# A change to a kernel

A Trainium2 kernel in Tile. Each change is traced through the code before it is run; then its result is given, and at the end why.

## The inputs

From the reference program:

~~~python
D_MODEL = 1024
BATCH = 1
SEQ = 256
DEPTH = 2
GRID_W = 64
CTX_LEN = 256
N_EVEN = (DEPTH + 1) // 2
N_ODD = DEPTH // 2
D_FF = 4 * D_MODEL
N_MOD = 6
EPS = 1e-6
F32 = jnp.float32
MLA_HEADS = 8
MLA_NOPE = 64
MLA_ROPE = 32
MLA_V = 64
MLA_QK = MLA_NOPE + MLA_ROPE
MLA_Q_RANK = 3 * D_MODEL // 8
MLA_KV_RANK = D_MODEL // 4
ROPE_THETA = 10000.0
Q_BLOCK = 128
GLA_HEADS = 4
GLA_DK = 64
GLA_DV = 128
GLA_GATE_RANK = 16
GLA_GATE_NORM = 16.0
GLA_CHUNK = 64
GDN_HEADS = 8
GDN_DK = 64
GDN_DV = 128
GDN_CONV = 3
GDN_CHUNK = 64
EVEN_SPLITS = (MLA_Q_RANK, MLA_KV_RANK, MLA_ROPE,
               GLA_HEADS * GLA_DK, GLA_HEADS * GLA_DK, GLA_HEADS * GLA_DV, GLA_HEADS * GLA_DV,
               2 * GLA_GATE_RANK)
EVEN_IN = 2240
MIX_WIDTH = MLA_HEADS * MLA_V + GLA_HEADS * GLA_DV
GDN_QKV = 2 * GDN_HEADS * GDN_DK + GDN_HEADS * GDN_DV
ODD_SPLITS = (GDN_QKV, GDN_HEADS * GDN_DV, 2 * GDN_HEADS, 2 * GDN_HEADS)
ODD_IN = 3104
GDN_WIDTH = GDN_HEADS * GDN_DV
HEAD_DIM = 64
def setup_inputs(seed=0):
    out = dict(first_inputs(seed))
    for name, value in second_inputs(seed + 1).items():
        if name != "x":
            out[name + "_2"] = value
    return out
def setup_inputs(seed=0):
    import zlib
    import numpy as np
    out = dict(_drawn_inputs(seed))
    spreads = {}
    factors = {'mla_q_norm': 8.0,
     'mla_kv_norm': 6.1,
     'gla_gate_bias': 5.291,
     'gla_o_norm': 4.798,
     'gdn_o_norm': 3.016,
     'mem_norm_2': 4.318,
     'b_gate_r_2': 42.192,
     'b_gate_i_2': 8.0,
     'sinks_2': 11.147,
     'norm_kv_2': 8.0}
    for name, (base, spread) in spreads.items():
        noise = np.random.default_rng([zlib.crc32(name.encode()), seed]).standard_normal(out[name].shape)
        drawn = base * np.exp(spread * noise) if base else spread * noise
        out[name] = jnp.asarray(drawn.astype(out[name].dtype))
    for name, factor in factors.items():
        out[name] = (out[name] * factor).astype(out[name].dtype)
    return out
~~~

## The kernel

This version passes the check below. Parts that the changes do not touch are left out, as marked.

~~~python
import numpy as np
import concourse.bass as bass
import concourse.tile as tile
from concourse import mybir
F32 = mybir.dt.float32
F32R = mybir.dt.float32r
I32 = mybir.dt.int32
BF16 = mybir.dt.bfloat16
AF = mybir.ActivationFunctionType
ALU = mybir.AluOpType
AX = mybir.AxisListType
PSUM = bass.MemoryType.PSUM
# ... lines 13 to 92 left out
def make_consts():
# ... lines 94 to 96 left out
    inv = np.float32(10000.0) ** (-np.arange(0, 16, 2, dtype=np.float32) / np.float32(16))
# ... lines 98 to 106 left out
    same = (j // 64) == (i // 64)
# ... lines 108 to 156 left out
def host_arrays(i):
# ... lines 158 to 203 left out
    ar["gr"] = np.ascontiguousarray(cat([i["w_gate_r_2"][0], i["w_gate_i_2"][0]], 0).transpose(1, 0, 2).reshape(128, 1536))
# ... lines 205 to 212 left out
class Kern:
    def __init__(self, tc, aps, dump=None, stop=None):
        self.tc, self.nc, self.aps = tc, tc.nc, aps
        self.dump_cb, self.stop = dump, stop
        self.hold = []
        nc = tc.nc
        self.V, self.A, self.G, self.T, self.S = nc.vector, nc.scalar, nc.gpsimd, nc.tensor, nc.sync
    def dump(self, name, tiles):
        if self.dump_cb is not None:
            for i, t in enumerate(tiles):
                self.dump_cb(f"{name}_{i}", t)
# ... lines 224 to 233 left out
    def mm_ps(self):
        return self.pmm.tile([128, 512], F32, tag="mm", name="mm")
# ... lines 236 to 241 left out
    def units(self, n, name, dt=F32):
        return [self.unit(f"{name}{i}", dt) for i in range(n)]
# ... lines 244 to 247 left out
    def ftiles(self, n, name, R, dt=F32):
        if R == 512:
            return self.units(n, name, dt)
        us = self.units((n + 1) // 2, name, dt)
# ... lines 252 to 262 left out
        st = self.pwst.tile([128, 1024], F32, tag="wst", name="wst")[:, :cols]
        self.S.dma_start(st, ap)
        hi = self.pws.tile([128, 1024], F32R, tag="whi", name="whi")[:, :cols]
# ... lines 266 to 272 left out
        T = self.T
# ... lines 274 to 280 left out
        T = self.T
# ... lines 282 to 286 left out
    def side_by_side(self, ws, ks, ah, al, R):
        ks = range(ks) if isinstance(ks, int) else ks
        out = [self.mm_ps()[:, :R] for _ in ws]
        self.k_tiles(ws, ks, ah, al, out, True, True)
        return out
    def k_tiles(self, ws, ks, ah, al, out, first, last, paired=False):
        for n, k in enumerate(ks):
            for i, ((hi, lo), ps) in enumerate(zip(ws, out)):
# ... lines 295 to 299 left out
    def proj_tm(self, ap, ah, al, ntt, emit):
        ps = [self.mm_ps() for _ in range((ntt + 1) // 2)]
# ... lines 302 to 310 left out
        V = self.V
# ... lines 312 to 320 left out
    def rstd_cols(self, accs, n, R=256):
        nb = R // 128
        cp = self.sm_ps()
        for tb in range(nb):
            for i, a in enumerate(accs):
# ... lines 326 to 329 left out
    def bcast_rows(self, y):
        nb = y.shape[-1]
        bc = self.sm_ps()
        for tb in range(nb):
            self.T.matmul(bc[:, tb * 128:(tb + 1) * 128], lhsT=y[:, tb:tb + 1].to_broadcast([128, 128]),
                          rhs=self.ident, start=True, stop=True)
        return bc[:, :nb * 128]
# ... lines 337 to 343 left out
    def sq_accs(self, accs, src, f, eng, s=slice(0, 256)):
        if len(accs) == f // 7:
            accs.append(self.unit("acc"))
# ... lines 347 to 350 left out
    def body(self, es):
        tc, nc = self.tc, self.nc
        V, A, G, S = self.V, self.A, self.G, self.S
# ... lines 354 to 357 left out
        self.pu = pool("units", 43)
# ... lines 359 to 362 left out
        self.pmm = pool("pmm", 4, space=PSUM)
# ... lines 364 to 373 left out
        with tc.tile_pool(name="ada", bufs=2) as self.pada:
# ... lines 375 to 378 left out
            self.fillers = [self.ada_steps(0, range(16, 48 - 8), (0, 1), crow, [self.V])]
# ... lines 380 to 384 left out
            self.fillers = [self.ada_steps(0, range(48 - 8, 48), (0, 1), crow, [self.V]), self.ada_steps(1, range(16), (0, 1), crow, [self.V]), self.ada_steps(1, range(16, 48), (0,), crow, [self.V])]
            norm = self.mlp(0, None, None, 512, norm, (1, 1))
        self.dump("hL0", [h[:, f] for h in self.hs for f in range(8)])
# ... lines 388 to 393 left out
        self.fillers, self.sides = [self.memory_prep()], [self.memory_kv(l) for l in range(2)]
        acc = self.residual_out("dout", mix, 1, 2, 256, fills=2)
        self.drain(1)
# ... lines 397 to 400 left out
        self.dump("x1", [self.h[:, f] for f in range(8)])
# ... lines 402 to 404 left out
    def prep_c(self):
        A, S, aps = self.A, self.S, self.aps
        A.dma_start(self.vecs, aps["vecs"])
        row, one = self.units(4, "crow"), self.unit("one")
# ... lines 409 to 413 left out
        for n in range(4):
            ps, t = self.mm_ps(), self.tmp()
# ... lines 416 to 419 left out
    def ada_first(self, crow):
        V, A, T, S = self.V, self.A, self.T, self.S
        o = VEC_OFF["c"][0]
        cv = self.vecs[:, o:o + 16]
        t, col = self.small(32, "nwp")[:, :16], self.pc.tile([128, 8, 2], F32, name="cst")
        A.activation(t, cv, AF.Tanh, scale=0.5)
        V.scalar_tensor_tensor(t, t, 1.0, cv, ALU.add, ALU.mult)
        V.tensor_scalar(col, t.rearrange("p (b k) -> p k b", b=2), 0.5, None, ALU.mult)
        ps, pt = [self.mm_ps(), self.mm_ps()], "t" in 'kkkkhc.kkk.k.ttA.wttttttrrrrwT....' and self.mm_ps()
        rings = [{"s": self.pst, "w": self.pwst}[x] for x in 'sssswwww']
        rest = self.ada_steps(0, (12, 13, 14, 15), (0, 1), crow, [self.V, self.G], [{"s": self.pst, "w": self.pwst}[x] for x in 'ssssssss'])
        k = n = 0
        self.ready = []
        for c in 'kkkkhc.kkk.k.ttA.wttttttrrrrwT....':
            if c == "k":
                w = rings[k].tile([128, 1024], F32, tag="wst", name="adas")
                S.dma_start(w, self.aps["adas"][k])
                for i in range(2):
                    T.matmul(ps[i][0:2], lhsT=col[:, k], rhs=w[:, 512 * i:512 * i + 512], start=k == 0, stop=k == 7)
                k += 1
            elif c == "h":
                S.dma_start(self.h.rearrange("p t r -> p (t r)"), self.aps["xT"])
            elif c == "c":
                S.dma_start(self.hc.rearrange("p t r -> p (t r)"), self.aps["cT"])
            elif c == "r":
                next(rest)
            elif c == "w":
                self.ready.append(self.load_w(self.aps["ew"][len(self.ready)]))
            elif c == "t":
                w = self.unit("adat")
                S.dma_start(w, self.aps["adat"][n])
                T.matmul(pt[0:2], lhsT=col[:, n], rhs=w, start=n == 0, stop=n == 7)
# ... lines 452 to 455 left out
            elif c == "T":
                self.ada_cols([pt], self.mods[0][:, 4:8].unsqueeze(1), self.vec("adab0")[:, 4:8].unsqueeze(1))
            else:
                yield
    def ada_cols(self, ps, out, bias):
        n, cp = len(ps), self.sm_ps()
        for i, p in enumerate(ps):
# ... lines 463 to 469 left out
    def ada_steps(self, l, tiles, conds, crow, engs, rings=None):
        V, A, G = self.V, self.A, self.G
        for i, n in enumerate(tiles):
            w = (rings.pop(0) if rings else self.pwst).tile([128, 1024], F32, tag="wst", name="adaw")
# ... lines 474 to 484 left out
    def side(self, n):
        for _ in range(n):
            while self.sides:
                try:
                    next(self.sides[0])
# ... lines 490 to 492 left out
    def fill(self, n):
        for _ in range(n):
            while self.fillers:
                try:
                    next(self.fillers[0])
                    break
                except StopIteration:
                    self.fillers.pop(0)
    def by_turns(self, gens, turns):
        left = set(range(len(gens)))
        while left:
            for i in turns:
                if i in left:
                    try:
                        next(gens[i])
                        yield
                    except StopIteration:
                        left.discard(i)
    def drain(self, n):
        keep = len(self.fillers) - n
        while len(self.fillers) > max(keep, 0):
            self.fill(1)
    def mod(self, l, j):
        return self.mods[l][:, 8 * j:8 * j + 8, :]
    def memory_prep(self):
        memT = self.units(4, "memT")
# ... lines 519 to 523 left out
        self.mkT, self.mv = ([u.rearrange("p (t i) -> p t i", t=2) for u in self.units(2, n)] for n in ("mkT", "mv"))
# ... lines 525 to 533 left out
    def memory_kv(self, l):
        ah, al = self.mem
        mk, mv = self.aps[f"mk{l}"], self.aps[f"mv{l}"]
        for t in range(2):
            ps = self.mm_ps()[:, :256]
# ... lines 539 to 541 left out
        ps = self.mm_ps()
# ... lines 543 to 555 left out
    def norm_mod(self, n, l, accs, R, crow=None, sides=(0, 0, 0)):
        V, A = self.V, self.A
        if crow is not None:
            steps = self.ada_first(crow)
            next(steps)
            accs = self.sq_start()
            next(steps)
# ... lines 563 to 565 left out
        if crow is not None:
            next(steps)
        bc = self.bcast_rows(y)
# ... lines 569 to 572 left out
        def gains(fs):
            w = self.vec(f"n{n}_{l}")[:, fs].unsqueeze(2).to_broadcast([128, fs.stop - fs.start, nb])
# ... lines 575 to 578 left out
        for f in range(8):
            if crow is not None and (f == 0 or f > 3):
                next(steps)
                gains(slice(f, f + (1 if f else 4)))
            t = self.tmp(R)
            for b in range(nb):
                s = slice(256 * b, 256 * b + 256)
                V.tensor_tensor(t[:, s], self.hs[b][:, f], bc[:, s], ALU.mult)
                A.activation(t[:, s], t[:, s], AF.Identity, scale=g[:, f, b:b + 1], bias=sh[:, f, b:b + 1])
            self.split(t, ah[f], al[f])
        self.dump(f"ah{l}{n}", [t.bitcast(F32) for t in ah])
        self.dump(f"al{l}{n}", [t.bitcast(F32) for t in al])
        return ah, al
    def norm_halves(self, n, l, accs):
        V, A = self.V, self.A
        g = self.pc.tile([128, 8, 2], F32, name=f"gain{l}{n}")
        sh, sc = self.mod(l, 0 if n == 1 else 3), self.mod(l, 1 if n == 1 else 4)
        V.scalar_tensor_tensor(g, sc, 1.0, self.vec(f"n{n}_{l}").unsqueeze(2).to_broadcast([128, 8, 2]), ALU.add, ALU.mult)
        self.na = ah, al = self.units(8, "ah", F32R), self.units(8, "al", F32R)
        for b in (1, 0):
# ... lines 599 to 601 left out
            bc = self.bcast_rows(y)
            for f in range(8):
                t = self.tmp(256)
                V.tensor_tensor(t, self.hs[b][:, f], bc, ALU.mult)
# ... lines 606 to 608 left out
    def last_tiles(self, ws, kt, ah, al, emit, norm):
        ps = [self.mm_ps() for _ in ws]
        for b in (1, 0):
            s = slice(256 * b, 256 * b + 256)
            for i, w in enumerate(ws):
                self.gemm_fm(w, kt, [a[:, s] for a in ah], [a[:, s] for a in al], ps[i][:, s])
                emit(i + 8 - len(ws), b, ps[i])
                if b == 0 and i in (0, 1):
                    next(norm)
    def first_tiles(self, ws, norm):
        ah, al = self.na
        ps = [self.mm_ps() for _ in ws]
        for b in (1, 0):
# ... lines 622 to 629 left out
            for i, w in enumerate(ws):
                self.gemm_fm(w, 8, *a, ps[i][:, s])
                if i in (0, 1):
                    next(norm)
# ... lines 634 to 641 left out
    def residual_out(self, wname, mix, l, gate, R, cols=slice(0, 1024), norm=None, fills=0):
# ... lines 643 to 646 left out
        for f in range(4 if norm else 8):
            ps = self.mm_ps()[:, :R]
            self.gemm_fm(weights(f), k, *mix, ps)
            self.fill(fills)
# ... lines 651 to 654 left out
        self.dump(f"h_{wname}", [h[:, f] for h in self.hs for f in range(8)])
        return norm or accs
    def mlp(self, l, ah, al, R, norm=None, after=None, side_at=None):
        V, A, G = self.V, self.A, self.G
# ... lines 659 to 661 left out
        for q in range(4):
# ... lines 663 to 669 left out
            for f in range(8):
                if f < len(lead):
                    ps = lead[f]
                else:
                    ps = self.mm_ps()[:, :R]
                    self.gemm_fm(self.load_w(w1[8 * q + f]), 8, ah, al, ps)
                self.fill(int(f >= 1 * len(lead)) + int(R == 512 and q > 1) * (f % 4 == 0))
# ... lines 677 to 683 left out
            for f in range(4 if q == 3 and after else 8):
# ... lines 685 to 688 left out
                else:
                    ps = self.mm_ps()[:, :R]
                    self.gemm_fm(self.load_w(w2[8 * q + f]), 8, hh, hl, ps)
                if q < 3:
                    self.fill(1)
                self.add_residual(ps, f, gt, bs, accs, G if f < 6 else V)
        if after:
            self.drain(3)
# ... lines 697 to 700 left out
    def even_mixer(self, ah, al):
        V, A, G, T, S = self.V, self.A, self.G, self.T, self.S
# ... lines 703 to 706 left out
        ckh, ckl = self.units(2, "ckh", F32R), self.units(2, "ckl", F32R)
        cqh, cql = self.units(3, "cqh", F32R), self.units(3, "cql", F32R)
        kg = self.unit("kg")
        gq, gk, gv, gs = self.units(2, "gq"), self.units(2, "gk"), self.units(4, "gv"), self.units(4, "gs")
        lead = self.side_by_side(self.ready, 8, ah, al, 512)
        for t in range(14):
            if t == 10:
                for c in range(2):
                    self.proj_tm(self.aps["ewv"][2 * c:2 * c + 2], ah, al, 4,
                                 lambda tt, ps: A.copy(gv[tt][:, c * 256:c * 256 + 256], ps))
                    self.fill(3)
            if t < len(lead):
                ps = lead[t]
            else:
                ps = self.mm_ps()
                self.gemm_fm(self.load_w(ew[t]), 8, ah, al, ps)
                self.fill(1 + t % 2)
# ... lines 724 to 726 left out
            elif t < 5:
                self.split_scaled(ps, self.vec("qn")[:, t - 2:t - 1], cqh[t - 2], cql[t - 2])
# ... lines 729 to 741 left out
        ada, self.fillers = self.fillers[0], [gla]
# ... lines 743 to 745 left out
        for _ in gla:
# ... lines 747 to 749 left out
        for _ in ada:
            pass
        for _ in out:
# ... lines 753 to 760 left out
    def mla(self, ada, ck, cq, kg, acc_kv, acc_q, mh, ml):
        V, A, G, T, S = self.V, self.A, self.G, self.T, self.S
# ... lines 763 to 768 left out
        kr = self.unit("kr")
# ... lines 770 to 779 left out
        def project(g):
            qc, kc = self.units(4, "qc"), self.units(4, "kc")
# ... lines 782 to 837 left out
        def transposes(h):
            p = work.pop(h)
            pts = [None] * 3
            for n in (2, 0, 1):
                pt = self.sm_ps()
                for b in range(4):
                    kt, qt = 2 * n + b // 2, b % 2
                    src = p[qt][:, kt * 128:kt * 128 + 128] if n < 2 else p[2][:, qt * 256 + (kt - 4) * 128:qt * 256 + (kt - 4) * 128 + 128]
                    T.transpose(pt[:, b * 128:b * 128 + 128], src, self.ident)
                pts[n] = self.xunit("pT")
                A.copy(pts[n], pt) if n < 2 else V.tensor_copy(pts[n], pt)
# ... lines 849 to 859 left out
        for i in range(10):
# ... lines 861 to 870 left out
            if i % 2 == 0 and i > 0:
                po = outputs(i - 2)
                mh.append(self.unit("mh", F32R))
                ml.append(self.unit("ml", F32R))
                self.split(po, mh[-1], ml[-1])
            for _ in range(int('1111112111'[i])):
                next(ada, None)
            self.fill(int('0001211101'[i]))
    def gla(self, kg, gup, gq, gk, gv, gs, mh, ml):
        V, A, G, T, S = self.V, self.A, self.G, self.T, self.S
# ... lines 881 to 888 left out
        for d in range(2):
            for j in range(2):
                ps = self.mm_ps()
# ... lines 892 to 905 left out
        def states(j):
            qd, ki, st = qds[j], kis[j], sts[j]
            for d in range(2):
# ... lines 909 to 918 left out
                qdt = self.units(2, "qd")
# ... lines 920 to 932 left out
                pt = self.sm_ps()
                for blk in range(4):
                    T.transpose(pt[:, blk * 128:blk * 128 + 128], ke[:, blk * 128:blk * 128 + 128], self.ident)
                keT = self.units(2, "keT")
                for n in range(2):
                    G.memset(keT[n][64 - n * 64:128 - n * 64], 0.0)
                    A.copy(keT[n][n * 64:n * 64 + 64], pt[n * 64:n * 64 + 64])
                Sst = self.units(2, "Sst")
# ... lines 941 to 955 left out
                qd.append(qdt)
                ki.append(kit)
                st.append({c: Ss[n - 1] for n, c in enumerate(order) if n > 0})
                yield
        def outputs(j):
            qd, ki, st = qds[j], kis[j], sts[j]
            aa = []
            for hh in range(2):
                ad = []
                for d in range(2):
                    pa = self.mm_ps()
# ... lines 967 to 972 left out
                    ad.append(a)
                G.tensor_tensor(ad[0], ad[0], ad[1], ALU.add)
                aa.append(ad[0])
            yield
            x = self.small(32, "nwx")[:, :8]
            on = self.units(2, "on")
            for half in range(2):
                po = self.mm_ps()
# ... lines 981 to 1000 left out
            for hh in range(2):
                pt = self.sm_ps()
                for blk in range(4):
                    T.transpose(pt[:, blk * 128:blk * 128 + 128], on[blk // 2][:, ((blk % 2) * 2 + hh) * 128:((blk % 2) * 2 + hh) * 128 + 128], self.ident)
                t = self.tmp()
                V.scalar_tensor_tensor(t, pt, half_on, gs[2 * j + hh], ALU.mult, ALU.mult)
                mh.append(self.unit("mh", F32R))
                ml.append(self.unit("ml", F32R))
                self.split(t, mh[-1], ml[-1])
            yield
        parts = {"0": states(0), "1": states(1), "a": outputs(0), "b": outputs(1)}
        for c in '0000a111a1babb':
            next(parts[c])
            yield
    def odd_mixer(self, norm):
        V, A, G, T, S = self.V, self.A, self.G, self.T, self.S
        dw, pc = self.aps["dw"], self.pc
        def proj(t, R, lo_eng=None):
            if t < len(lead):
                return lead[t]
            ps = self.mm_ps()[:, :R]
# ... lines 1022 to 1044 left out
        def l2_bc(y, p, nb):
            bc, yb = self.sm_ps(), self.tmp(nb * 128)
            A.copy(yb.rearrange("p (n i) -> p n i", i=64), y[:, 2 * p * nb:2 * (p + 1) * nb].unsqueeze(2).to_broadcast([128, 2 * nb, 64]))
            for blk in range(nb):
                s = slice(blk * 128, blk * 128 + 128)
                T.matmul(bc[:, s], lhsT=yb[:, s], rhs=self.ident, start=True, stop=True)
            return bc[:, :nb * 128]
# ... lines 1052 to 1072 left out
        self.dump("Rw", [Rw])
        Rm = self.units(2, "Rm")
# ... lines 1075 to 1099 left out
        selh = self.units(2, "selh")
# ... lines 1101 to 1104 left out
        Vt = [self.units(4, f"Vt{g}") for g in range(2)]
        def values():
            def tiles(p, vT):
                for g in (1, 0):
                    pt = self.sm_ps()
                    for cl in range(4):
                        T.transpose(pt[:, cl * 128:cl * 128 + 128], vT[g][:, cl * 128:cl * 128 + 128], self.ident)
                    A.activation(Vt[g][p], pt, AF.Copy, scale=0.5)
            last = None
            for p in range(4):
                vT = self.units(2, "vT")
# ... lines 1116 to 1124 left out
        value_steps = values()
        kr = self.units(4, "kr")
        kps = self.sm_ps()
        for p in range(5):
            if p < 4:
                conv(proj(1 + p, 512, G if 'VVVV'[p] == 'G' else V), 4 + p, [(kr[p], slice(0, 512))], 2)
            if p > 0:
                l2_cols(kps, kr[p - 1], p - 1, 4)
        for _ in range(2):
            next(value_steps)
# ... lines 1135 to 1151 stand in the diff
        def decays(g, p):
            gbs, dds = [self.sm_ps()[:, :256] for _ in range(2)], [self.tmp(256) for _ in range(2)]
            for d in range(2):
                dp = slice(32 * d, 32 * d + 32)
                T.matmul(gbs[d], lhsT=selh[d][dp, p * 128:p * 128 + 128], rhs=Rw[dp, g * 256:g * 256 + 256], start=True, stop=True)
            for d in range(2):
                V.tensor_tensor(cv(dds[d]), cv(gbs[d]), gcol[:, 4 * g:4 * g + 4, d * 4 + p:d * 4 + p + 1].to_broadcast([128, 4, 64]), ALU.subtract)
            return list(zip(gbs, dds))
        def systems(g):
# ... lines 1161 to 1168 stand in the diff
                    gb, dd = both[d]
                    Dm, Db = self.tmp(256), self.tmp(256)
                    V.tensor_scalar(Dm, dd, 0.0, None, ALU.min if d == 0 else ALU.max)
                    A.activation(Dm, Dm, AF.Exp, scale=1.0 if d == 0 else -1.0)
                    G.tensor_tensor(cv(Db), cv(Dm), nbeta[:, 4 * g:4 * g + 4, n:n + 1].to_broadcast([128, 4, 64]), ALU.mult)
                    V.tensor_tensor(Us[g][:, n * 4:n * 4 + 4], cv(gr), cv(Db), ALU.mult)
                if p % 2:
                    yield
        def query_parts(qn):
            qd, qkD = (([[u[:, p * 256:p * 256 + 256] for p in range(4)] for u in (self.wide(nm), self.wide(nm))])
                       for nm in ("qd", "qkD"))
            self.qparts = qd, qkD
            for p in range(4):
                qk = self.mm_ps()[:, :256]
                for cl in range(4):
                    T.matmul(qk[:, cl * 64:cl * 64 + 64], lhsT=Kbd[0][p][:, cl * 128:cl * 128 + 128],
                             rhs=qn[p][:, cl * 64:cl * 64 + 64], start=True, stop=True)
                both = decays(0, p)
                for d in range(2):
                    gb, dd = both[d]
                    eg, Dm, qm = self.tmp(256), self.tmp(256), self.tmp(256)
                    A.activation(eg, gb, AF.Exp)
                    G.tensor_tensor(qd[d][p], qn[p], eg, ALU.mult)
                    V.tensor_scalar(Dm, dd, 0.0, None, ALU.min)
                    A.activation(Dm, Dm, AF.Exp)
                    V.tensor_tensor(cv(qm), cv(qk), self.con("mU" if d == 0 else "mL").unsqueeze(1).to_broadcast([128, 4, 64]), ALU.mult)
                    G.tensor_tensor(qkD[d][p], qm, Dm, ALU.mult)
                yield
# ... lines 1197 to 1201 left out
        def invert_blocks(g):
            UD, WD, WTD = (self.pd.tile([128, 1024], F32, tag=n, name=n) for n in ("UD", "WD", "WTD"))
            for h in range(2):
                for blk in range(2):
                    S.dma_start(UD[lanes(h, blk)].rearrange("q (a b) -> a q b", a=32), Us[g][quad(h, blk), :, blk * 32:blk * 32 + 32])
            L, W, pr = self.wide("L"), self.wide("W"), self.units(2, "pr")
            S.dma_start(L, UD)
            G.memset(W, 0.0)
            G.memset(W[:, ::33], 1.0)
            Lv, Wv = L.rearrange("p (a b) -> p a b", a=32), W.rearrange("p (a b) -> p a b", a=32)
            for a in range(31):
                n = 31 - a
                pv = pr[a % 2][:, :(a + 1) * n].rearrange("p (c b) -> p c b", b=n)
                (V if g else G).tensor_tensor(pv, Wv[:, 0:a + 1, a:a + 1].to_broadcast([128, a + 1, n]),
                                                             Lv[:, a, a + 1:32].unsqueeze(1).to_broadcast([128, a + 1, n]), ALU.mult)
                V.tensor_tensor(Wv[:, 0:a + 1, a + 1:32], Wv[:, 0:a + 1, a + 1:32], pv, ALU.add)
                yield
            S.dma_start(WD, W)
            WT = L
            V.tensor_copy(WT.rearrange("p (b a) -> p b a", b=32), W.rearrange("p (a b) -> p b a", a=32))
            S.dma_start(WTD, WT)
            inv[g] = WD, WTD
        def solve_factors(g):
            WD, WTD = inv[g]
            Ca, Cb = ([u.rearrange("p (q c) -> p q c", q=16) for u in self.units(2, n)] for n in ("Ca", "Cb"))
            for d in range(2):
                for h in range(2):
                    for blk in range(2):
                        ln = lanes(h, blk, d * 16, 16)
# ... lines 1231 to 1238 stand in the diff
            G.tensor_tensor(cb1, cb1,
                            bb.unsqueeze(3).to_broadcast([128, 4, 4, 32]), ALU.mult)
            XT = facs[g] = [self.units(4, f"XT{d}") for d in range(2)]
            qm = self.con("qm").unsqueeze(1).unsqueeze(3).to_broadcast([128, 4, 4, 32])
            for d in range(2):
                for p in range(4):
                    n = d * 4 + p
                    (G if p % 2 else V).tensor_tensor(XT[d][p].rearrange("p (c q r) -> p c q r", c=4, q=4),
                                                      Ca[d][:, p * 4:p * 4 + 4].unsqueeze(2).to_broadcast([128, 4, 4, 32]), qm, ALU.mult)
                pp = [self.mm_ps(), self.mm_ps()]
# ... lines 1249 to 1256 left out
                pq = [self.mm_ps(), self.mm_ps()]
# ... lines 1258 to 1261 left out
                for h in range(2):
                    o = quad(h, d)
                    for p in range(4):
                        dst = XT[d][p].rearrange("p (c m) -> p c m", c=4)[o, :, h * 64 + 32 - 32 * d:h * 64 + 64 - 32 * d]
# ... lines 1266 to 1272 left out
        def transposed_keys(g):
            Ktk = self.units(4, "Ktk")
            for p in range(4):
                pt = self.sm_ps()
                for cl in range(4):
                    T.transpose(pt[:, cl * 128:cl * 128 + 128], Kbd[g][p][:, cl * 128:cl * 128 + 128], self.ident)
# ... lines 1279 to 1293 stand in the diff
        for p in range(5):
            if p < 4:
# ... lines 1296 to 1302 stand in the diff
            for t in range(8):
                ps = proj(17 + t, 256, G if 'VGVGVGVV'[t] == 'G' else V)
                A.activation(gs[t], ps, AF.Tanh, scale=0.5)
                V.scalar_tensor_tensor(gs[t], gs[t], 1.0, ps, ALU.add, ALU.mult)
                if t == 0:
                    qy = l2_rstd(qps, 16)
                if 2 <= t < 6:
# ... lines 1310 to 1336 stand in the diff
                last = g == 0 and s == 3
                cls = [s, 3 - s]
                kss = [slice(cl * 128, cl * 128 + 128) for cl in cls]
                prs = [slice(p * 128, p * 128 + 128) for p in range(4)]
                rr, ys, vss = [None] * 2, [None] * 2, [None] * 2
                for d in range(2):
                    c, ks, S0 = 4 * g + cls[d], kss[d], St[d]
# ... lines 1344 to 1346 left out
                    kS, r = self.mm_ps(), self.tmp()
                    for p in range(4):
                        T.matmul(kS[:, prs[p]], lhsT=Kbd[g][p][:, ks], rhs=S0[:, prs[p]], start=True, stop=True)
# ... lines 1350 to 1353 left out
                for d in range(2):
                    c, ks = 4 * g + cls[d], kss[d]
                    ys[d] = y = self.mm_ps()
                    for p in range(4):
                        T.matmul(y[:, prs[p]], lhsT=XT[d][p][:, ks], rhs=rr[d][p], start=True, stop=True)
# ... lines 1359 to 1371 left out
                S1s = list(St)
                if not last:
                    for d in range(2):
                        c, ks, S0 = 4 * g + cls[d], kss[d], St[d]
                        sS, S1 = self.mm_ps(), self.unit("S1")
                        for p in range(4):
                            T.matmul(sS[:, prs[p]], lhsT=Ktk[p][:, ks], rhs=vss[d][:, prs[p]], start=True, stop=True)
# ... lines 1379 to 1385 left out
                if g == 0:
                    for d in range(2):
                        cl, S0 = cls[d], St[d]
                        xs = slice(cl * 64, cl * 64 + 64)
# ... lines 1390 to 1393 left out
                            for po, hp in zip(pos, hps):
                                T.matmul(po[hp, prs[p]], lhsT=qkD[d][p][hp, xs], rhs=ys[d][hp, prs[p]], start=False, stop=True)
                        for po, hp in zip(pos, hps):
                            if s < 2:
                                A.copy(oo[cl][hp], po[hp])
                            else:
# ... lines 1400 to 1412 stand in the diff
            sq = self.tmp()
            A.activation(sq, oo[c], AF.Square)
            V.tensor_reduce(x[:, 4 * c:4 * c + 4], sq.rearrange("p (n v) -> p n v", n=4), AX.X, ALU.add)
        V.tensor_scalar(x, x, 1.0 / 128, EPS, ALU.mult, ALU.add)
        y = self.newton(x, 16)
# ... lines 1418 to 1427 left out
        for p in range(4):
            pt, t = self.sm_ps(), self.tmp()
            for c in range(4):
                T.transpose(pt[:, c * 128:c * 128 + 128], oo[c][:, p * 128:p * 128 + 128], self.ident)
            pv = pt.rearrange("v (c h i) -> v h c i", c=4, h=2)
# ... lines 1433 to 1437 left out
    def final_norm(self, accs):
# ... lines 1439 to 1441 left out
        bc = self.bcast_rows(y)
        self.side(1)
        fs = self.folds("mpre0")
        for f in range(8):
            h = self.h[:, f]
            self.V.scalar_tensor_tensor(h, h, self.vec("fin")[:, f:f + 1], bc, ALU.mult, ALU.mult)
# ... lines 1448 to 1452 left out
    def squares(self, tiles=range(8), done=()):
        out = []
        for f in tiles:
            if f % 2 == 0:
                self.sq2 = self.tmp()
            out.append(self.sq2[:, (f % 2) * 256:(f % 2) * 256 + 256])
# ... lines 1459 to 1469 left out
    def rstd_bc(self, accs):
        self.hold = []
        y = self.rstd_cols(accs, 1024)
        bc = self.unit("bc")[:, :256]
        self.A.copy(bc, self.bcast_rows(y))
        return y, bc
    def second_block(self, acc, a):
        V, S = self.V, self.S
# ... lines 1478 to 1481 left out
        self.dump("hb0", [self.h[:, f] for f in range(8)])
        acc, akv, a = self.ffn(0, acc, a, ("nkv", "mpre1"))
        bc, *kv = self.shared_kv(akv, acc)
        mix, first = self.swa_mixer(a, bc, kv)
        acc, a = self.post_norm("out1", 8, lambda f: [(self.aps["out1"][f], 8)], mix, "mpost1", first=first, folds=("fpre1",))
        self.dump("hb1", [self.h[:, f] for f in range(8)])
        self.ffn(1, acc, a, ())
    def lead_out(self, name, n, ks, mh, ml):
        ws = [self.load_w(self.aps[name][f]) for f in range(n)]
        banks = [self.mm_ps() for _ in range((n + 1) // 2)]
        out = [banks[f // 2][:, (f % 2) * 256:(f % 2) * 256 + 256] for f in range(n)]
        self.k_tiles(ws, ks, mh, ml, out, True, False, True)
        return ws, out, [k for k in range(8) if k not in ks]
    def post_norm(self, name, kt, weights, a, w, last=False, sides=(0, 0, 0), first=None, folds=()):
        V, A, G = self.V, self.A, self.G
# ... lines 1497 to 1502 left out
        for f in range(8):
            ps = lead[f] if f < len(lead) else self.mm_ps()[:, :256]
            k0 = 0
            ws = weights(f) if f >= len(lead) else []
            for n, (ap, k) in enumerate(ws):
# ... lines 1508 to 1515 left out
        bc = self.bcast_rows(y)
        self.side(sides[2])
        accs, fs = [], self.folds(*folds)
        for f in range(8):
            h = self.h[:, f]
            V.scalar_tensor_tensor(mx[f], mx[f], self.vec(w)[:, f:f + 1], bc, ALU.mult, ALU.mult)
# ... lines 1522 to 1534 left out
    def ffn(self, l, acc, a, folds):
        V, A, G = self.V, self.A, self.G
# ... lines 1537 to 1539 left out
        y, bc = self.rstd_bc(acc)
        def proj(n):
            if n < len(lead):
                return lead[n]
            ps = self.mm_ps()[:, :256]
            self.gemm_fm(self.load_w(self.aps[f"fin{l}"][n]), 8, ah, al, ps)
            return ps
        for f in range(22):
            pg = proj(2 * f)
            g, t, u = self.tmp(256), self.tmp(256), self.tmp(256)
            V.tensor_mul(g, pg, bc)
# ... lines 1551 to 1553 left out
            V.scalar_tensor_tensor(u, pu, 0.5, bc, ALU.mult, ALU.mult)
            G.tensor_tensor(u, u, g, ALU.mult)
            self.split(u, fh[f], fl[f])
        return self.post_norm(f"fo{l}", 22, lambda f: [(self.aps[f"fo{l}"][f, k][:, :n * 128], n) for k, n in enumerate((8, 8, 6))],
                              (fh, fl), f"fpost{l}", last=l == 1, sides=(1, 0, 9), folds=folds)
    def lru_mixer(self, a, accs):
        V, A, G, T = self.V, self.A, self.G, self.T
        gr = self.units(3, "gr")
        for n in range(3):
            self.S.dma_start(gr[n], self.aps["gr"][:, n * 512:n * 512 + 512])
        kc, kn, hb = self.lru_consts()
        wa = self.aps["wa"]
        cw, cb = self.vec("cw2"), self.vec("cb2")
        pairs = [self.units(3, n) for n in ("lx", "lt", "li", "le")]
# ... lines 1568 to 1570 left out
        y, bc = self.rstd_bc(accs)
        def proj(n, eng=None):
            if n in lead:
                return lead[n]
            ps = self.mm_ps()[:, :256]
# ... lines 1576 to 1578 left out
        mem = self.memory_attention(0, self.memory_queries(lambda t: proj(6 + t), bc), mh[6:], ml[6:])
        for k in range(6):
            ps = proj(k)
            if k == 3:
                next(mem)
            xr = self.tmp(256)
            V.tensor_mul(xr, ps, bc)
# ... lines 1586 to 1589 left out
            for b, o in enumerate((t[k], gi[k])):
                g = self.sm_ps()[:, :256]
                T.matmul(g, lhsT=gr[(6 * b + k) // 4][:, (6 * b + k) % 4 * 128:(6 * b + k) % 4 * 128 + 128], rhs=x[k], start=True, stop=True)
                A.activation(o, g, AF.Tanh, scale=0.5, bias=hb[:, 6 * b + k:6 * b + k + 1])
            A.activation(e[k], t[k], AF.Exp, scale=kn[:, k:k + 1], bias=kn[:, k:k + 1])
            A.activation(t[k], t[k], AF.Tanh, scale=kc[:, k:k + 1], bias=kc[:, k:k + 1])
            V.scalar_tensor_tensor(gi[k], gi[k], 1.0, x[k], ALU.add, ALU.mult)
            if k == 9:
                next(mem)
        self.dump("mem0", [u.bitcast(F32) for u in mh[6:]])
        y = self.units(3, "ly")
        ss = []
        def roots():
            for n in range(3):
                ss.append(self.tmp())
# ... lines 1605 to 1616 left out
        def gate(k):
            g, x2 = x[k], self.tmp(256)
            V.tensor_mul(g, proj(8 + k, 'GGGVGG'[k] == "G" and G or V), bc)
# ... lines 1620 to 1627 left out
        for c in '0mr21ab4AcB35LCDEF':
            if c == "r":
                roots()
            elif c == "m":
                next(mem)
# ... lines 1633 to 1641 left out
    def lru_consts(self):
        V, A, G = self.V, self.A, self.G
# ... lines 1644 to 1647 left out
        e, s, s2, p, kc, kn = (self.pc.tile([128, 6], F32, name=f"lc{n}") for n in range(6))
# ... lines 1649 to 1659 left out
        V.tensor_scalar(kc, lam, -1.0, 0.0, ALU.mult, ALU.max)
        V.scalar_tensor_tensor(kc, p, 2.0, kc, ALU.mult, ALU.add)
        V.tensor_scalar(kn, kc, -4.0, None, ALU.mult)
        V.tensor_scalar(kc, kc, 2.0, None, ALU.mult)
        return kc, kn, hb
    def memory_queries(self, proj, bc):
        q = self.ftiles(2, "mq", 256)
        for t in range(2):
            self.V.tensor_mul(q[t], proj(t), bc)
        return q
    def memory_attention(self, l, q, mh, ml):
        V, A, T = self.V, self.A, self.T
# ... lines 1672 to 1674 left out
        def scores(t):
            ss = [self.mm_ps() for _ in range(2)]
            for qt in range(2):
                for par, hp in enumerate(hps):
# ... lines 1679 to 1692 left out
        def outputs(t):
            pts = []
            for par in range(2):
                pt = self.mm_ps()
                for b in range(4):
                    mt, qt = b // 2, b % 2
                    T.transpose(pt[:, b * 128:b * 128 + 128], ptile[t, par][:, qt * 256 + mt * 128:qt * 256 + mt * 128 + 128], self.ident)
                pts.append(self.xunit("pT"))
                A.copy(pts[-1], pt)
            for mt in range(2):
                for par, hp in enumerate(hps):
# ... lines 1704 to 1713 left out
    def partial_rope(self, ps, bc, out):
        V, G = self.V, self.G
# ... lines 1716 to 1718 left out
        self.T.matmul(sw, lhsT=self.con("perm16"), rhs=x, start=True, stop=True)
# ... lines 1720 to 1722 left out
    def shared_kv(self, a, accs):
        k, v = self.units(1, "sk")[0], self.units(1, "sv")[0]
        lead = self.side_by_side([self.load_w(self.aps["sk"][t], self.G) for t in range(2)], 8, *a, 256)
        y, bc = self.rstd_bc(accs)
        for t, ps in enumerate(lead):
# ... lines 1728 to 1731 left out
    def swa_mixer(self, a, bc, kv):
        V, A, G, T = self.V, self.A, self.G, self.T
# ... lines 1734 to 1776 left out
        def outputs(tg, qt):
            sc = work.pop((tg, qt))
            pts = {}
            for kt in range(1 + qt):
                for par in range(2):
                    pt = self.mm_ps()[:, :384]
# ... lines 1783 to 1828 left out
~~~

## The check

Each version is built for the chip and then run in the instruction-level simulator with its race detector on. The run must end, and the outputs must be finite and agree with the reference within bounds. A version can fail by a data race, a semaphore race, a deadlock, NaN or inf, wrong values, a read of memory that it has not written, or a refusal by the build. The simulator fills memory that was never written with NaN and refuses most reads of bytes that still belong to an earlier tile. Tile gives a tile its slot at its first write; tiles of one tag take their slots in the order in which the code first writes them, while other ready work may be reordered; a deadlock over slots is found when the kernel is built.

## Change 1, to the kernel above

~~~diff
--- before.py
+++ after.py
@@ -1135,17 +1135,17 @@
         ky = l2_rstd(kps, 32)
         for _ in range(0):
             next(value_steps)
-        Kbd = [self.units(4, f"Kbd{g}") for g in range(2)]
         for p in range(4):
-            bc = l2_bc(ky, p, 4)
-            V.tensor_mul(kr[p], kr[p], bc)
-            for g in (1, 0):
+            V.tensor_mul(kr[p], kr[p], l2_bc(ky, p, 4))
+        Kbd = [None, None]
+        def block_keys(g):
+            Kbd[g] = self.units(4, f"Kbd{g}")
+            for p in range(4):
                 G.memset(Kbd[g][p], 0.0)
                 v = Kbd[g][p].rearrange("p (c m) -> p c m", c=4)
                 for h in range(2):
                     hp = slice(h * 64, h * 64 + 64)
                     A.copy(v[hp, :, h * 64:h * 64 + 64], kr[p][hp, g * 256:g * 256 + 256].rearrange("p (c i) -> p c i", c=4))
-        self.dump("kn", kr)
         Us = [self.hc.rearrange("p t r -> p (t r)").rearrange("p (q b) -> p q b", q=32), self.px.tile([128, 32, 64], F32, tag="Uc", name="Uc", bufs=1)]
         def cv(x):
             return x.rearrange("p (c i) -> p c i", c=4)
@@ -1161,8 +1161,9 @@
             for p in range(4):
                 gr = self.mm_ps()[:, :256]
                 for cl in range(4):
-                    T.matmul(gr[:, cl * 64:cl * 64 + 64], lhsT=Kbd[g][p][:, cl * 128:cl * 128 + 128],
-                             rhs=kr[p][:, g * 256 + cl * 64:g * 256 + cl * 64 + 64], start=True, stop=True)
+                    for h in range(2):
+                        kc = kr[p][h * 64:h * 64 + 64, g * 256 + cl * 64:g * 256 + cl * 64 + 64]
+                        T.matmul(gr[h * 64:h * 64 + 64, cl * 64:cl * 64 + 64], lhsT=kc, rhs=kc, start=True, stop=True)
                 both = decays(g, p)
                 for d in range(2):
                     n = d * 4 + p
@@ -1231,8 +1232,6 @@
                         S.dma_start(Ca[d][quad(h, blk)], (WD if d == 0 else WTD)[ln].rearrange("q (r c) -> r q c", r=32))
                         S.dma_start(Cb[d][quad(h, blk)], (WTD if blk == 0 else WD)[ln].rearrange("q (r c) -> r q c", r=32))
             yield
-            for _ in gates:
-                self.fill(2)
             cs = slice(4 * g, 4 * g + 4)
             bb = beta[:, cs, 4:8].rearrange("p c n -> p n c")
             cb1 = Ca[1].rearrange("p (n c) r -> p n c r", n=4)
@@ -1279,15 +1278,20 @@
                 A.copy(Ktk[p], pt)
             return Ktk
         inv = {}
-        for g in (1, 0):
-            for n, _ in enumerate(systems(g)):
-                for _ in range((1, 1, 1, 1)[2 * (1 - g) + n]):
-                    next(value_steps)
-                self.fill((6, 6, 6, 6)[2 * (1 - g) + n])
-            self.fillers.append(invert_blocks(g))
-        self.fillers = [self.by_turns(self.fillers, (0, 1))]
+        St, facs, solver = [None, None], [None, None], [solve_factors(0), solve_factors(1)]
+        for _ in systems(1):
+            next(value_steps)
+        self.fillers = [invert_blocks(1)]
+        for _ in systems(0):
+            next(value_steps)
+            self.fill(6)
+        block_keys(1)
         for _ in value_steps:
-            self.fill(4)
+            self.fill(6)
+        while 1 not in inv:
+            self.fill(1)
+        next(solver[1])
+        self.fillers = [invert_blocks(0)]
         qr = self.units(2, "qr")
         qn = [qr[p // 2][:, (p % 2) * 256:(p % 2) * 256 + 256] for p in range(4)]
         qps = self.sm_ps()
@@ -1296,7 +1300,9 @@
                 conv(proj(13 + p, 256, G if 'VGVG'[p] == 'G' else V), p, [(qn[p], slice(0, 256))], 1)
             if p > 0:
                 l2_cols(qps, qn[p - 1], p - 1, 2)
-            self.fill(4)
+            if p == 1:
+                Ktk = transposed_keys(1)
+            self.fill(2)
         gs = self.ftiles(8, "gs", 256)
         def gates():
             qy = None
@@ -1310,27 +1316,18 @@
                     V.scalar_tensor_tensor(qn[t - 2], qn[t - 2], 0.125, l2_bc(qy, t - 2, 2), ALU.mult, ALU.mult)
                 yield
         gates = gates()
-        for _ in range(5):
-            next(gates)
-            self.fill(4)
-        while 1 not in inv:
-            self.fill(1)
-        St = [None, None]
+        for n, _ in enumerate(gates):
+            if n == 1:
+                block_keys(0)
+            if n > 2:
+                next(solver[1], None)
+            self.fill(2)
+        for _ in solver[1]:
+            pass
         qd = qkD = oo = None
-        facs, solver = [None, None], [solve_factors(0), solve_factors(1)]
         for g in (1, 0):
-            Ktk = transposed_keys(g)
-            for _ in solver[g]:
-                pass
             XT = facs[g]
-            if g == 1:
-                parts = query_parts(qn)
-            for _ in range(0):
-                next(parts, None)
-            self.dump(f"XT{g}", XT[0] + XT[1])
             if g == 0:
-                for _ in parts:
-                    pass
                 qd, qkD = self.qparts
                 oo = self.units(4, "oo")
             for s in range(4):
@@ -1400,13 +1397,22 @@
                                 V.tensor_add(oo[cl][hp], oo[cl][hp], po[hp])
                 St = S1s
                 if g == 1:
-                    for i in (1, 2, 2, 3, 3):
-                        if i == s:
-                            self.drain(1)
-                            next(solver[0], None)
-                if g == 1 and s < 3:
-                    for _ in range((0, 1, 1, 2)[1 + s]):
-                        next(parts, None)
+                    self.fill(6)
+            if g == 1:
+                self.drain(1)
+                next(solver[0])
+                parts = query_parts(qn)
+                for _ in range(2):
+                    next(parts)
+                Ktk = transposed_keys(0)
+                next(solver[0])
+                next(parts)
+                next(solver[0])
+                next(parts)
+                for _ in solver[0]:
+                    pass
+                for _ in parts:
+                    pass
         self.dump("oo", oo)
         x = self.small(32, "nwx")[:, :16]
         for c in (1, 2, 0, 3):
~~~

### Trace

1. The diff, in order.
 - Hunk 1: `kr` is scaled for all four `p`. The eight `Kbd` units become `block_keys(g)`, four units per call, called later.
 - Hunk 2: the Gram matmul in `systems` reads `kr` halves directly. The two `h` write `gr[0:64]` and `gr[64:128]` of one "mm" bank.
 - Hunk 3: `solve_factors` no longer runs `gates`.
 - Hunk 4: `St, facs, solver` move up. `invert_blocks(1)` runs to its end, `next(solver[1])` runs, and `invert_blocks(0)` becomes the filler.
 - Hunk 5: `Ktk = transposed_keys(1)` moves into the query loop, at `p == 1`.
 - Hunk 6: all `gates` steps run here, with `block_keys(0)` at `n == 1` and solver steps at `n > 2`.
 - Hunk 7: after the g=1 loop come the solver 0, `query_parts` and `transposed_keys(0)` steps.

2. Names. Is `Kbd[1]` set before `transposed_keys(1)`? `block_keys(1)` runs before the query loop. `Kbd[0]` is set at gate 1, and its readers `query_parts`, `transposed_keys(0)` and the g=0 state loop run after the g=1 loop. `inv[1]` exists after `while 1 not in inv`. By the end of `drain(1)` the single filler is exhausted, so `inv[0]` exists before `next(solver[0])`. Each read has its writer.

3. Generators. `systems` yields at p=1 and p=3, so the two calls take four `value_steps`, as before. `query_parts` yields four times, and 2+1+1 `next` calls use exactly those. `next(solver[0])` without a default needs three yields; one is printed, and others may stand in the left-out lines 1249 to 1256 and 1266 to 1272. That is not decided here. Are earlier fillers lost by `self.fillers = [invert_blocks(1)]`? The three fillers set before `mlp` are emptied by its `self.drain(3)`, so none was pending.

4. Gram values. The old product of block-diagonal keys with `kr` gave, for half h, the 64x64 Gram of that half's keys. The new one has K=64, M=64, N=64, with lhsT and rhs both starting at partition 64h and the output at 64h. For cl=0, h=0 it fills rows 0-63, columns 0-63; for cl=3, h=1, rows 64-127, columns 192-255. All of `gr` is written, and the values agree. Each matmul has `start=True` and nothing accumulates, so cleared bits do no harm.

5. Gram banks. May two row tiles write one bank? The row tiles start at 0 and 64, and both write the one tile `gr`. The Trainium skill's PSUM page quotes the vendor that different row tiles cannot access the same bank at the same time, while its measured collision is for one bank and one quadrant. Here the quadrants are 0-1 and 2-3. `decays` and the `pos` pair give each row tile its own PSUM tile. This stays a possible bank conflict in the simulator.

6. The "units" pool has 43 slots: `self.pu = pool("units", 43)`. The body of `unit` is left out, so the count takes `units` as drawing on that pool. The printed even mixer supports that reading: ah/al 16, ck 4, cq 6, kg 1, gq 2, gk 2, gv 4, gs 4 make 39, which fits.

7. Old standing set when `gs` is first written. ah/al take 16 (`self.units(8, "ah", F32R), self.units(8, "al", F32R)`), held for the gate projections 17 to 24. `Vt` takes 8, `Kbd` 8, `selh` 2 (read by `decays` in `query_parts`), `qr` 2 and `gs` 4. The sum is 40. The two `pr` pairs go beyond that, but inversion needs no later unit to finish, so they leave by themselves. The old `Ca`, `Cb` and `XT` came after every gate: `for _ in gates` stood after the solver's first yield, and the first five gates ran earlier still. Only `Ca`, `Cb` (4) and `Ktk` (4) could precede the last three gates, and a wait there needs a closer look.

8. That closer look: with `Ktk` and `Ca`/`Cb` the old demand is 48 while ah/al live. The remaining gates first-write no new "units" tile but one, since `gs` is made by `ftiles` as 4 units for 8 halves and the first five gates touch three of them. One `gs` unit (gates 6 and 7) is first written late, after `Ktk` and `Ca`/`Cb` in code order. Whether tags are per name is in the left-out `unit`; if units share one tag, the old order is already tight, so the count may be off by a few slots or some unit may live elsewhere. The old code builds, so the true limit tolerates about 48 there.

9. New standing set. At `next(solver[1])`: ah/al 16, `Vt` 8, `Kbd[1]` 4, `kr` 4 (still needed by `block_keys(0)`), `selh` 2, `Ca`/`Cb` 4, making 38. Then `qr` 2 gives 40, `Ktk` 4 gives 44, `gs` 4 gives 48 and `Kbd[0]` 4 gives 52 before the last `kr` read. The `pr` pair of g=0 is extra. This exceeds step 8's doubtful 48 by 4, and the pool's 43 by 9.

10. Who can release? `kr` goes only after `Kbd[0]` has been written. ah/al go only after gate 7, whose `gs` unit is first written after `Kbd[0]`. `Ca`/`Cb` go only after `XT[1]`, eight units first written from gate 3 on. `Ktk`, `Kbd[1]` and `Vt` wait for the state loop, which needs `XT`. Every holder waits on a unit first written later. With `XT` the demand grows by 8 more while gates 4 to 7 still hold ah/al.

11. Remaining places. `wide` tiles: L and W for g=1, then for g=0, then four for `query_parts` after the drain; the old code held as many at once. `WD` and `WTD` of g=1 are read by `next(solver[1])`, which the code places before `invert_blocks(0)` writes its own. GpSimd memsets `Kbd` in SBUF, and ScalarE copies from `kr` in SBUF; both are legal.

12. Forecast. The leading fault is slot exhaustion: hoisting `Ca`/`Cb`, `Ktk` and `XT[1]` above the last gates, while `kr` waits for `Kbd[0]`, leaves more live units than slots and no holder that can go first. It would be found at the build, before the simulator could meet the possible row-tile bank conflict of step 5. The left-out `unit` and the tight old count keep some doubt.

Verdict before the run: it deadlocks (chance of passing: 22 in 100).

### Result

The version deadlocked.

~~~text
DeadlockException: Deadlock detected!
Tile mm_7664 (needed by I-7667, InstMatmult from kernel.py::1251) is waiting for a slot of tag 'mm' (without tag= or offset=, a tile's tag is its name) of pool 'pmm' (bufs=4); all of that tag's slots are held by mm_7467, mm_7516, mm_7569, mm_7612.
Tile whi_9048 (needed by I-9050, InstTensorCopy from kernel.py::256) is waiting for a slot of tag 'whi' (without tag= or offset=, a tile's tag is its name) of pool 'ws' (bufs=4); all of that tag's slots are held by whi_7708, whi_7793, whi_7877, whi_7956.
Tile wst_9301 (needed by I-9302, InstDMACopy from kernel.py::264) is waiting for a slot of tag 'wst' (without tag= or offset=, a tile's tag is its name) of pool 'wst' (bufs=5); all of that tag's slots are held by wst_9046, wst_9104, wst_9149, wst_9194, wst_9239.
Tile Ktk3_7334 (needed by I-7358, InstTensorCopy from kernel.py::1278) is waiting for a slot of tag 'u' of pool 'units' (bufs=43); all of that tag's slots are held by Ca0_7210, Ca1_7211, Cb0_7212, Cb1_7213, Kbd10_7049, Kbd11_7050, Kbd12_7051, Kbd13_7052, Ktk0_7331, Ktk1_7332, Ktk2_7333, Rw_6295, Vt00_6343, Vt01_6344, Vt02_6345, Vt03_6346, Vt10_6347, Vt11_6348, Vt12_6349, Vt13_6350, ah0_5902, ah1_5903, ah2_5904, ah3_5905, ah4_5906, ah5_5907, ah6_5908, ah7_5909, al0_5910, al1_5911, al2_5912, al3_5913, al4_5914, al5_5915, al6_5916, al7_5917, kr0_6351, kr1_6352, kr2_6353, kr3_6354, qr0_7230, selh0 [cut]
If the tiles on a line above must be live at the same time, raise bufs= for their tag or give some of them another tag.
  line 1830, in kernel: with tile.TileContext(nc) as tc:
~~~

## Trying a fix

Steps 9 and 10 found it: Ktk3_7334 waits on the 43 "units" slots. Held are ah/al 16, Vt 8, kr 4, Kbd1 4, Ca/Cb 4, Ktk 3, Rw, qr0, selh0 and one name cut off. The gates must free ah/al before Kbd, Ktk and XT are written.

~~~diff
--- before.py
+++ after.py
@@ -1286,5 +1286,4 @@
             next(value_steps)
             self.fill(6)
-        block_keys(1)
         for _ in value_steps:
             self.fill(6)
@@ -1301,6 +1300,4 @@
             if p > 0:
                 l2_cols(qps, qn[p - 1], p - 1, 2)
-            if p == 1:
-                Ktk = transposed_keys(1)
             self.fill(2)
         gs = self.ftiles(8, "gs", 256)
@@ -1317,10 +1314,9 @@
                 yield
         gates = gates()
-        for n, _ in enumerate(gates):
-            if n == 1:
-                block_keys(0)
-            if n > 2:
-                next(solver[1], None)
+        for _ in gates:
             self.fill(2)
+        for g in (1, 0):
+            block_keys(g)
+        Ktk = transposed_keys(1)
         for _ in solver[1]:
             pass
~~~

Through the gates the standing units are ah/al 16, Vt 8, Rw 1, selh 2, kr 4, Ca/Cb 4, qr 2 and gs 4: 41 of 43, leaving two for the passing pr pair. Afterwards ah/al go, and Kbd, Ktk and XT peak near 41 once kr is gone. The margin is thin against left-out units, and the row-tile bank conflict of step 5 was never reached, so it may show now. Chance of passing: 66 in 100.

The patched version passed the check.

The run passes, which bears out slot exhaustion and shows no second fault from the Gram tiles of step 5; the patched version was not run on a chip. The patch cures the fault and gives up the early `block_keys`, `transposed_keys(1)` and gate-time solver steps; no hunk was tested alone. "The gates must free ah/al before Kbd, Ktk and XT are written" is too strong: the unchanged kernel writes `Kbd` before the gates.

## Why change 1 failed

The deciding rule is the stated Tile rule: tiles of one tag are first written in code order, so a waiting tile holds back every later first write of its tag, those that would free its holders included. Before the change, `kr` could end once both `Kbd` groups were written and `systems(0)` had run, ahead of the query loop, and `transposed_keys(1)` and `Ca`/`Cb` came after five gates. The full 'mm' tag is a link, since it holds back the last gates' matmuls, which read ah/al; the full 'whi' and 'wst' tags are likely consequences.

On a chip. The build stops while the instructions are being ordered, so no program exists and nothing reaches a chip.

The trace in hindsight. The forecast was right. Steps 9 and 10 decided it.

Steps 7, 8 and 9 omit `Rw`: "The sum is 40" is 41, "48" is 49, and "making 38" is 39. Step 9 also counts all four `gs` units before the last `kr` read. `block_keys(0)` runs after gates 0 and 1, which write at most two `gs` units, so the demand there is 50 or 51 with `Rw`. "52", "by 4" and "by 9" are therefore false. Step 7 "`Ca`, `Cb` and `XT` came after every gate" is false for `Ca`/`Cb`: their DMAs stand before the yield that precedes `for _ in gates`. A late fourth `gs` unit would have 40 standing units, `Ktk` 4 and `Ca`/`Cb` 4 before it, 48 in all, but the last gates' matmuls need 'mm' slots and no unit, so ah/al could go first. "the true limit tolerates about 48 there" is false: the message gives 43 slots for tag 'u'. Step 9 puts `qr` 2 before `Ktk`; only `qr0` is, and 39+1+4 is 44, one over 43.

Step 6 rested on left-out `unit`; tag 'u' confirms it. Step 3 left the yields of `solve_factors` open; the build traced the whole kernel before it met the deadlock, so the three `next(solver[0])` calls found theirs. Step 5 feared a conflict in the simulator: the patched version keeps the Gram lines and passed, so the simulator raises none there. That does not settle the two row tiles in one bank for a chip.

To carry over. When a change hoists work that fills a shared slot tag, count the live tiles at each first write in code order, and check whether what frees each holder must first-write a later tile of the same tag.
